# A change to a kernel

A Trainium2 kernel in raw Bass for eight cores. Each change is traced through the code before it is run; then its result is given, and at the end why.

## The inputs

From the reference program:

~~~python
D_MODEL = 1024
BATCH = 1
SEQ = 2048
DEPTH = 1
MEM_LEN = 256
EXPAND = 2
D_MIX = EXPAND * D_MODEL
D_CONV = 3 * D_MIX // 8
D_GMLP = 3 * D_MIX // 8
D_XATT = D_MIX - D_CONV - D_GMLP
N_XHEADS = 4
XHEAD_DIM = D_XATT // N_XHEADS
CONV_WIDTH = 31
N_CONV_GROUPS = D_CONV // 128
CHUNK = 128
GMLP_HEAD = 128
N_GMLP_HEADS = D_GMLP // GMLP_HEAD
ALPHA = (2.0 * DEPTH) ** 0.25
BETA = (8.0 * DEPTH) ** -0.25
LN_EPS = 1e-5
D_IN_PROJ = 3 * D_CONV + 3 * D_GMLP + 2 * D_XATT
kernel_name = "hybrid_conv_gmlp_memxattn_deepnorm"
_drawn_inputs = setup_inputs
def setup_inputs(seed: int = 0) -> dict:
    key = jax.random.key(seed)
    ks = jax.random.split(key, 20)
    f32 = jnp.float32
    L = DEPTH
    nrm = lambda k, shp: jax.random.normal(k, shp, f32)
    return {
        "x": nrm(ks[0], (BATCH, SEQ, D_MODEL)),
        "mem": nrm(ks[1], (BATCH, MEM_LEN, D_MODEL)),
        "w_in": nrm(ks[2], (L, D_MODEL, D_IN_PROJ)) * D_MODEL ** -0.5,
        "b_in": 0.02 * nrm(ks[3], (L, D_IN_PROJ)),
        "conv_w": nrm(ks[4], (L, CONV_WIDTH, D_CONV)) * CONV_WIDTH ** -0.5,
        "conv_b": 0.02 * nrm(ks[5], (L, D_CONV)),
        "conv_ln_g": 1.0 + 0.05 * nrm(ks[6], (L, D_CONV)),
        "conv_ln_b": 0.02 * nrm(ks[7], (L, D_CONV)),
        "gmlp_ln_g": 1.0 + 0.05 * nrm(ks[8], (L, D_GMLP)),
        "gmlp_ln_b": 0.02 * nrm(ks[9], (L, D_GMLP)),
        "gmlp_ws": nrm(ks[10], (L, N_GMLP_HEADS, CHUNK, CHUNK)) * CHUNK ** -0.5,
        "gmlp_bs": 1.0 + 0.05 * nrm(ks[11], (L, N_GMLP_HEADS, CHUNK)),
        "w_kv": nrm(ks[12], (L, D_MODEL, 2 * D_XATT)) * D_MODEL ** -0.5,
        "b_kv": 0.02 * nrm(ks[13], (L, 2 * D_XATT)),
        "w_out": nrm(ks[14], (L, D_MIX, D_MODEL)) * (D_MIX ** -0.5) * BETA,
        "b_out": 0.02 * nrm(ks[15], (L, D_MODEL)),
        "ln_g": 1.0 + 0.05 * nrm(ks[16], (L, D_MODEL)),
        "ln_b": 0.02 * nrm(ks[17], (L, D_MODEL)),
    }
def setup_inputs(seed=0):
    import zlib
    import numpy as np
    out = dict(_drawn_inputs(seed))
    spreads = {}
    factors = {'mem': 3.901,
     'b_in': 8.0,
     'conv_b': 8.0,
     'conv_ln_g': 22.166,
     'conv_ln_b': 59.451,
     'gmlp_ln_g': 37.279,
     'gmlp_ln_b': 198.394,
     'gmlp_bs': 25.392,
     'w_kv': 3.712,
     'b_kv': 49.342,
     'b_out': 18.961,
     'ln_b': 2.881}
    for name, (base, spread) in spreads.items():
        noise = np.random.default_rng([zlib.crc32(name.encode()), seed]).standard_normal(out[name].shape)
        drawn = base * np.exp(spread * noise) if base else spread * noise
        out[name] = __import__('jax').numpy.asarray(drawn.astype(out[name].dtype))
    for name, factor in factors.items():
        out[name] = (out[name] * factor).astype(out[name].dtype)
    return out
~~~

## The kernel

This version passes the check below. Parts that the changes do not touch are left out, as marked.

~~~python
from contextlib import ExitStack
import numpy as np
import concourse.bass as bass
from concourse import mybir
P = 128
CORES = 8
HALO = 32
F32 = mybir.dt.float32
F32R = mybir.dt.float32r
ACT = mybir.ActivationFunctionType
ALU = mybir.AluOpType
AX = mybir.AxisListType
def panel_order(n_out):
    order = []
    for p in range(3):
        order += [("glu", p), ("a", p)]
    order += [("k", 0), ("k", 1), ("q", 0), ("q", 1), ("x_gate", 0), ("x_gate", 1), ("mem_v", 0), ("mem_v", 1)]
    for kind in ("v", "u", "gmlp_gate", "conv_gate"):
        order += [(kind, p) for p in range(3)]
    return order + [("out", n) for n in range(n_out)]
FIRST = {"a": 0, "glu": 6, "conv_gate": 12, "u": 18, "v": 24, "gmlp_gate": 30, "q": 36, "x_gate": 40}
FIRST_KV = {"k": 0, "mem_v": 4}
Y_FIRST = [12, 14, 6, 8, 10, 0, 2, 4]
def layer(nc, x, x_rows, mem, weights, columns, ws, bias_rows, out_rows, out):
    KD, XW = x.shape[1:]
    OWN, D = x_rows.shape
    MEM = mem.shape[2]
    NH = ws.shape[1]
    DC = NH * P
    NG = DC // P
    DX = bias_rows.shape[1] - 2 * DC
    NX = DX // P
    T = OWN // P
    MC = MEM // P
    HALF = 512
    LAST, _, PW = weights.shape
    PC = PW // KD
    N_OUT = (2 * DC + DX) // PC
    IN = LAST - N_OUT
    NC_IN = (6 * DC + 2 * DX) // P
    KV = 2 * NX
    NV = NC_IN + KV + 5 * NG
    TAPS = (columns.shape[1] - NV - 1) // NG
    ALPHA = 2.0 ** 0.25
    EPS = 1e-5
    SCALE = float(P) ** -0.5
    C2 = DC // 2
    KH = KD // 2
    assert NG == 6 and NH == 6 and NX == 4 and KD == 8 and T == 2 and MC == 2 and D == 2 * HALF
    assert TAPS - 1 <= HALO and XW == HALO + OWN and OWN == PC and MEM == PC and PW == 2 * D
    panels = panel_order(N_OUT)
    assert len(panels) == LAST
    first, y_first = FIRST, Y_FIRST
    GATES = 3
    WARM = 18
    LATE = 3
    side = {9: [("row_sum", 0)], 10: [("score", 0)], 11: [("score", 1)], 14: [("p_turn", 0)], 15: [("p_turn", 1)],
            16: [("attend", 0)], 17: [("attend", 1)], 21: [("mix", 0)], 22: [("mix", 1)], 23: [("mix", 2)],
            IN: [("c_turn", 0), ("c_turn", 1)], IN + 1: [("c_spread", 0)]}
    PAIR_USES = [s for j in sorted(side) for s in side[j]]
    use_of = {k: u for u, k in enumerate(PAIR_USES)}
    tap_ops = iter([(g, k) for g in range(NG) for k in range(TAPS + 1)])
    TAP_COUNTS = [9, 9, 9, 9, 9, 10, 10, 10, 9, 8, 9, 13, 12, 10, 9, 9, 11, 9, 8, 4, 4, 2]
    assert sum(TAP_COUNTS) == NG * (TAPS + 1)
    tap_plan = {2 + i: [next(tap_ops) for _ in range(n)] for i, n in enumerate(TAP_COUNTS)}
    WR = 3
    PIECES = {0: (1, 1, 2, 2, 1, 1), 1: (2, 2, 2, 2), 2: (4, 4)}
    XQ = len(PIECES[0])
    pieces_of = lambda j: len(PIECES[j]) if j in PIECES else 1
    pieces_to = lambda j: sum(pieces_of(i) for i in range(j + 1))
    k_piece = lambda j, n: slice(sum(PIECES[j][:n]), sum(PIECES[j][:n + 1]))
    def piece(j, n, part="all"):
        k = k_piece(j, n) if j in PIECES else slice(0, KD)
        at, width = k.start * PC, (k.stop - k.start) * PC
        cut = at + (3 * width // 8 if j < 5 or j == LAST - 1 else 7 * width // 8 if j < IN else 6 * width // 8)
        return {"all": slice(at, at + width), "gpsimd": slice(at, cut), "vector": slice(cut, at + width)}[part]
    OUT_PARTS = [(t, slice(half * HALF, (half + 1) * HALF)) for t in range(T) for half in range(2)]
    APART = OUT_PARTS[1]
    QUARTER = HALF // 2
    LAST_QUARTERS = [slice(HALF + q * QUARTER, HALF + (q + 1) * QUARTER) for q in range(2)]
    ctx = ExitStack()
    with ctx:
        def sb(name, shape, dt=F32, where=ctx):
            return where.enter_context(nc.sbuf_tensor(name, shape, dt))
        def sem(name):
            return ctx.enter_context(nc.semaphore(name))
        PS = ctx.enter_context(nc.psum_tensor("banks", [P, 8, HALF], F32))
# ... lines 88 to 101 left out
        ident = sb("ident", [P, P])
# ... lines 103 to 108 left out
        N_LN = 3 * T
        bn = sb("bn", [P, N_LN, 4, 6])
        mv = sb("mean_var", [P, N_LN, 2])
        ve = sb("var_eps", [P, N_LN])
        rstd = sb("rstd", [P, N_LN])
# ... lines 114 to 121 left out
        ws_low = sb("ws_lower", [P, NH, P], F32, early)
        early.close()
        yp = sb("y_split", [P, N_OUT, 2, 2 * OWN], F32R)
        early = ExitStack()
        kt = sb("k_split", [P, 2, NX, MEM], F32R, early)
        early.close()
        mixed = sb("mix_scaled", [P, 2, 2, T, P])
        gated = sb("gate_tmp", [P, GATES, 2, OWN])
        early = ExitStack()
        x_hi = sb("x_hi", [P, KD, XW], F32R, early)
        x_lo = sb("x_lo", [P, KD, XW], F32R, early)
        early.close()
        out_bc = sb("out_rows", [P, 3, D])
# ... lines 135 to 142 left out
        vec_col = lambda k, c: cols[:, NC_IN + KV + k * NG + c:NC_IN + KV + k * NG + c + 1]
        CONV_B, CONV_G, CONV_BETA, GMLP_G, GMLP_BETA = range(5)
# ... lines 145 to 148 left out
        PAIR = 2 * 2 * MC * OWN
        p_part = lambda part, p: qpv[:, p * PAIR + part * PAIR // 2:p * PAIR + (part + 1) * PAIR // 2].rearrange(
            "p (h c s) -> p h c s", h=2, c=MC)
        q_part = lambda part, hd: qpv[:, PAIR + (hd * 2 + part) * OWN:PAIR + (hd * 2 + part + 1) * OWN]
        v_part = lambda part, t: qpv[:, (part * T + t) * DC:(part * T + t + 1) * DC]
        y_part = lambda part, n: yp[:, n, part, :].rearrange("p (c s) -> p c s", c=2)
        y_pair = lambda n: y[:, y_first[n]:y_first[n] + 2, :]
        c_norm = h[:, :, 0:OWN]
        def pair_of(kind, i):
            p = use_of[(kind, i)] % 2
            return PS[:, 2 * p:2 * p + 2, :]
        def bank_of(j, c=0):
            if j < 6:
                return PS[:, 4 + (2 * j + c) % 3, 0:XW]
            return PS[:, 4 + (j - 6) % 3, :].rearrange("p (c s) -> p c s", c=2)
        out_bank = lambda t, half: PS[:, ((6, 4), (5, 7))[t][half], :]
        quarter_bank = lambda q: out_bank(0, q)[:, 0:QUARTER]
        acc = [PS[:, 7, k * OWN:(k + 1) * OWN] for k in range(2)]
        mix_sums = lambda p: pair_of("mix", p).rearrange("p a (t n s) -> p a t n s", t=T, n=2)
        x_landed = [sem(f"x{n}_landed") for n in range(XQ)]
        mem_landed, rows_landed = sem("memory_landed"), sem("residual_landed")
        w_landed = [sem(f"w_landed{s}") for s in range(WR)]
        piece_landed = {(j, n): sem(f"panel{j}_piece{n}_landed") for j in PIECES for n in range(pieces_of(j))}
        cols_landed, ws_landed = sem("columns_landed"), sem("ws_landed")
        bias_landed, out_rows_landed = sem("bias_rows_landed"), sem("out_rows_landed")
        stored = sem("out_stored")
# ... lines 175 to 187 left out
        vm_added, vm_hi, vm_split = sem("memory_v_biased"), sem("memory_v_hi"), sem("memory_v_split")
        v_added, v_ready = sem("v_biased"), sem("v_ready")
        ln_stats, ln_mean, ln_var, ln_rstd = sem("ln_stats"), sem("ln_mean_var"), sem("ln_var_eps"), sem("ln_rstd")
        v_normed, vn_hi = sem("v_normed"), sem("v_norm_hi")
        vn_split = [sem("v_norm_split_by_gpsimd"), sem("v_norm_split_by_vector")]
        u_ready, gg_ready, gate_ready = sem("u_ready"), sem("gmlp_gate_ready"), sem("conv_gate_ready")
        mix_done, mix_scaled, mix_gated = sem("mixed"), sem("mix_scaled"), sem("mix_times_u")
        scored, max_ready, nmax_ready = sem("scored"), sem("score_max_ready"), sem("neg_max_ready")
        exp_done, inv_ready = sem("exp_done"), sem("inv_sums_ready")
        p_ready = sem("probs_ready")
        p_turned, p_hi, p_split = sem("probs_turned"), sem("probs_hi"), sem("probs_split")
        pv_done, attended = sem("pv_done"), sem("attended")
        c_turned, c_widened, c_spread = sem("conv_turned"), sem("conv_moments_wide"), sem("conv_moments_spread")
        c_centred, c_normed, c_act = sem("conv_centred"), sem("conv_normed"), sem("conv_activated")
        gate_used = sem("gate_tmp_used")
        y_hi_ready, y_split = sem("y_hi_ready"), sem("y_split_ready")
# ... lines 204 to 206 left out
        LN_V, LN_C, LN_O = 0, T, 2 * T
        STATS_V, STATS_C = 3 * T, 3 * T + 2 * T
        def landed(j, n):
            if j in PIECES:
                return piece_landed[j, n], 16
            return w_landed[j % WR], 16 * sum(i not in PIECES for i in range(j % WR, j + 1, WR))
        def bank_released(j):
            kind, p = panels[j]
            return {"glu": (sig_ready, 2 * (p + 1)), "a": (h_raw, 2 * (p + 1)), "k": (k_split, 2 * (p + 1)),
                    "q": (q_split, 2 * (p + 1)), "x_gate": (x_gate_ready, 2 * (p + 1)), "mem_v": (vm_added, p + 1),
                    "v": (v_added, p + 1), "u": (u_ready, 2 * (p + 1)), "gmlp_gate": (gg_ready, 2 * (p + 1)),
                    "conv_gate": (gate_ready, 2 * (p + 1))}[kind]
        def chunk_released(n):
            kind, p = panels[n // 2]
            return (sig_ready if kind == "glu" else h_raw), 2 * p + n % 2 + 1
        def pair_released(u):
            kind, i = PAIR_USES[u]
            return {"row_sum": (bias_ready, NH), "score": (exp_done, i + 1), "p_turn": (p_split, i + 1),
                    "attend": (attended, i + 1), "mix": (mix_scaled, 4 * (i + 1)),
                    "c_turn": (ln_stats, STATS_V + 2 * (i + 1)), "c_spread": (c_normed, 1)}[kind]
        def y_final(n):
            return (attended, n + 1) if n < 2 else (gate_used, n - 1)
        block = ctx.enter_context(nc.Block())
        @block.sync
        def _(sp):
            def load_piece(j, n):
                e = piece(j, n)
                sp.dma_start(wstage[:, j % WR, e], weights[j][:, e]).then_inc(landed(j, n)[0], 16)
            def load_w(j):
                if j >= WR:
                    sp.wait_ge(w_lo_pool, pieces_to(j - WR))
                    sp.wait_ge(w_lo_dve, pieces_to(j - WR))
                for n in range(pieces_of(j)):
                    load_piece(j, n)
# ... lines 241 to 263 left out
            for n, (t, e) in enumerate(OUT_PARTS):
                if (t, e) == APART:
                    sp.wait_ge(apart_done, 1)
                else:
                    sp.wait_ge(ln_done, sum(part != APART for part in OUT_PARTS[:n + 1]))
                sp.dma_start(out[t * P:(t + 1) * P, e], rows[:, t, e]).then_inc(stored, 16)
            sp.wait_ge(stored, len(OUT_PARTS) * 16)
        @block.tensor
        def _(pe):
            def product(dst, terms):
                for n, (w, v) in enumerate(terms):
                    m = pe.matmul(dst, w, v, start=(n == 0), stop=(n == len(terms) - 1))
                return m
            def three(w, v, steps):
                return [(w(a, k), v(b, k)) for k in range(steps) for a, b in ((0, 0), (0, 1), (1, 0))]
# ... lines 279 to 329 left out
            def side_stage(kind, i):
# ... lines 331 to 366 left out
                elif kind == "mix":
                    for split in vn_split:
                        pe.wait_ge(split, 1)
                    for c in range(2):
                        hd = 2 * i + c
                        for t in range(T):
                            m = product(mix_sums(i)[:, c, t, :, :],
                                        [(v_part(a, t)[:, hd * P:(hd + 1) * P], wst[:, :, hd, :]) for a in range(2)])
                    m.then_inc(mix_done, 1)
                elif kind == "c_turn":
                    pe.wait_ge(conv_summed, NG)
                    for c in range(NG):
                        m = pe.transpose(dst[:, c // 3, c % 3 * P:(c % 3 + 1) * P],
                                         c_norm[:, c, i * P:(i + 1) * P], ident[:])
                    m.then_inc(c_turned, 1)
                elif kind == "c_spread":
                    pe.wait_ge(c_widened, 2)
                    for n in range(2):
                        for t in range(T):
                            m = pe.transpose(dst[:, 0, (n * T + t) * P:(n * T + t + 1) * P], mixed[:, 0, n, t, :], ident[:])
                    m.then_inc(c_spread, 1)
            def project_out(n, t, e, d, first_n=0, last_n=N_OUT - 1):
                s = (IN + n) % WR
                panel = whl[:, s, :, :].rearrange("p h (c n) -> p h c n", c=2)
                for c in range(2):
                    yh, yl = (y_part(a, n)[:, c, t * P:(t + 1) * P] for a in range(2))
                    wh, wl = (panel[:, b, c, e] for b in range(2))
                    pe.matmul(d, yh, wh, start=(n == first_n and c == 0), stop=False)
                    pe.matmul(d, yh, wl, start=False, stop=False)
                    m = pe.matmul(d, yl, wh, start=False, stop=(n == last_n and c == 1))
                return m
            def project_half(n, t, half):
                last_n = N_OUT - LATE - 1 if (t, half) == (T - 1, 1) else N_OUT - 1
                return project_out(n, t, slice(half * HALF, (half + 1) * HALF), out_bank(t, half), last_n=last_n)
            def out_operands(n):
                pe.wait_ge(w_lo_pool, pieces_to(IN + n))
                pe.wait_ge(w_lo_dve, pieces_to(IN + n))
                pe.wait_ge(y_split, n + 1)
            pe.wait_ge(const_ready, 1)
            for n in range(WARM):
# ... lines 407 to 437 left out
        def _(act):
            def hi_piece(j, n):
                e = piece(j, n)
                act.wait_ge(*landed(j, n))
                act.copy(whl[:, j % WR, 0, e], wstage[:, j % WR, e]).then_inc(w_hi, 1)
            def weight_hi(j):
                if j >= WR:
                    act.wait_ge(panel_done, j - WR + 1)
                for n in range(pieces_of(j)):
                    hi_piece(j, n)
            def evacuate(j):
# ... lines 449 to 456 left out
                for c in range(2):
# ... lines 458 to 467 left out
                    if kind == "k":
                        act.activation(kt[:, 0, 2 * p + c, :], src, ACT.Identity, bias=bias).then_inc(k_hi, 1)
                    elif kind == "q":
                        act.activation(q_part(0, 2 * p + c), src, ACT.Identity, bias=bias).then_inc(q_hi, 1)
                    elif kind == "x_gate":
                        act.activation(y[:, 12 + 2 * p + c, :], src, ACT.Silu, bias=bias).then_inc(x_gate_ready, 1)
                    elif kind == "u":
                        act.activation(y[:, 6 + 2 * p + c, :], src, ACT.Gelu_apprx_tanh, bias=bias).then_inc(u_ready, 1)
                    elif kind == "gmlp_gate":
                        act.activation(gated[:, p, c, :], src, ACT.Silu, bias=bias).then_inc(gg_ready, 1)
                    else:
                        act.activation(y[:, 2 * p + c, :], src, ACT.Silu, bias=bias).then_inc(gate_ready, 1)
            def x_hi_piece(n):
                k = k_piece(0, n)
                act.wait_ge(x_landed[n], 16)
                act.copy(x_hi[:, k, :], x_stage[:, k, :]).then_inc(x_hi_ready, 1)
            def exponentials(i):
                act.wait_ge(nmax_ready, i + 1)
                for c in range(2):
                    for t in range(T):
                        hd = 2 * i + c
                        m = act.activation(probs[:, i, c * T + t, :], pair_of("score", i)[:, c, t * MEM:(t + 1) * MEM],
                                           ACT.Exp, bias=nmx[:, hd, t:t + 1], scale=SCALE, accum_out=sums[:, hd, t:t + 1])
                m.then_inc(exp_done, 1)
            def normalise_probs(i):
                act.wait_ge(inv_ready, i + 1)
                for n in range(2 * T):
                    hd, t = 2 * i + n // T, n % T
                    m = act.activation(probs[:, i, n, :], probs[:, i, n, :], ACT.Identity, scale=inv[:, hd, t:t + 1])
                m.then_inc(p_ready, 1)
            def memory_v_hi(p):
                act.wait_ge(vm_added, p + 1)
                act.copy(vm[:, 0, :, p * PC:(p + 1) * PC], vm_full(p)).then_inc(vm_hi, 1)
            def probs_hi(i):
                act.wait_ge(p_turned, i + 1)
                act.copy(p_part(0, i), pair_of("p_turn", i).rearrange("p h (c s) -> p h c s", c=MC)).then_inc(p_hi, 1)
            def v_norm_hi(t):
                act.wait_ge(v_normed, t + 1)
                act.wait_ge(pv_done, 2)
                act.copy(v_part(0, t), v_act[:, t, :]).then_inc(vn_hi, 1)
            def y_hi(n):
                act.wait_ge(*y_final(n))
                act.copy(y_part(0, n), y_pair(n)).then_inc(y_hi_ready, 1)
            def conv_silu(p):
                act.wait_ge(c_normed, 1)
                act.wait_ge(gate_used, p + 1)
                for c in range(2):
                    g = 2 * p + c
                    act.activation(gated[:, p, c, :], c_norm[:, g, :], ACT.Silu, bias=vec_col(CONV_BETA, g),
                                   scale=vec_col(CONV_G, g)).then_inc(c_act, 1)
            act.wait_ge(const_ready, 1)
            act.activation(primed[:], ones[:, 0:1].bitcast(F32), ACT.Sigmoid)
            for n in range(XQ):
                x_hi_piece(n)
                hi_piece(0, n)
# ... lines 523 to 527 left out
            for j in range(IN):
# ... lines 529 to 537 left out
                if j == 2:
                    act.wait_ge(mem_landed, 16)
                    for k in (slice(0, KH), slice(KH, KD)):
                        act.copy(mem_parts[:, 0, k, :], mem_stage[:, k, :]).then_inc(mem_hi, 1)
                elif j == 6:
                    act.wait_ge(msk, 1)
                    act.copy(wst[:, 0, :, :], ws_low[:]).then_inc(ws_hi, 1)
                elif j == 11:
                    exponentials(0)
# ... lines 547 to 553 left out
                    y_hi(0)
                elif j == 18:
                    y_hi(1)
                elif j == 19:
                    for t in range(T):
                        v_norm_hi(t)
                elif j in (24, 25):
                    y_hi(j - 22)
            y_hi(4)
            weight_hi(IN + WR)
            weight_hi(IN + WR + 1)
            conv_silu(0)
            conv_silu(1)
            y_hi(5)
# ... lines 568 to 576 left out
            act.activation(rows[:, t, e], rows[:, t, e], ACT.Identity,
                           scale=rstd[:, LN_O + t:LN_O + t + 1]).then_inc(apart_scaled, 1)
        @block.gpsimd
        def _(pool):
            def weight_lo(j):
                for n in range(pieces_of(j)):
                    e = piece(j, n, "gpsimd")
                    pool.wait_ge(w_hi, pieces_to(j - 1) + n + 1)
                    pool.tensor_tensor(whl[:, j % WR, 1, e], wstage[:, j % WR, e], whl[:, j % WR, 0, e].bitcast(F32),
                                       ALU.subtract).then_inc(w_lo_pool, 1)
            def inv_std(count, n, width):
                pool.wait_ge(ln_var, count)
                pool.tensor_tensor(rstd[:, n:n + width], ve[:, n:n + width], neg_half[:, 0:width], ALU.pow).then_inc(ln_rstd, 1)
            pool.memset(ident[:], 0.0).then_inc(idr, 1)
            pool.memset(neg_half[:], -0.5)
            pool.wait_ge(idr, 1)
            pool.affine_select(out=ident[:], in_=ident[:], compare_op=ALU.not_equal, fill=1.0, base=0,
                               pattern=[[-1, P]], channel_multiplier=1).then_inc(idr, 1)
            for j in range(WR):
                weight_lo(j)
            for j in range(IN):
                if j == 3:
                    pool.wait_ge(mem_hi, 1)
                    pool.tensor_tensor(mem_parts[:, 1, 0:KH, :], mem_stage[:, 0:KH, :], mem_parts[:, 0, 0:KH, :].bitcast(F32),
                                       ALU.subtract).then_inc(mem_split[0], 1)
                weight_lo(j + WR)
                if j == 5:
                    pool.wait_ge(ws_landed, 16)
                    pool.affine_select(out=ws_low[:], in_=ws_nat[:], compare_op=ALU.is_ge, fill=0.0, base=0,
                                       pattern=[[0, NH], [1, P]], channel_multiplier=-1).then_inc(msk, 1)
                elif j == 7:
                    pool.wait_ge(ws_hi, 1)
                    pool.tensor_tensor(wst[:, 1, :, :], ws_low[:], wst[:, 0, :, :].bitcast(F32), ALU.subtract).then_inc(ws_split, 1)
                elif j in (12, 13):
                    p = j - 12
                    pool.wait_ge(vm_hi, p + 1)
                    e = slice(p * PC, (p + 1) * PC)
                    pool.tensor_tensor(vm[:, 1, :, e], vm_full(p), vm[:, 0, :, e].bitcast(F32),
                                       ALU.subtract).then_inc(vm_split, 1)
                elif j == 18:
                    inv_std(1, LN_V, T)
                elif j == 19:
                    pool.wait_ge(vn_hi, 1)
                    pool.tensor_tensor(v_part(1, 0), v_act[:, 0, :], v_part(0, 0).bitcast(F32),
                                       ALU.subtract).then_inc(vn_split[0], 1)
                elif 21 <= j < 24:
                    p = j - 21
                    pool.wait_ge(mix_scaled, 4 * (p + 1))
                    pool.wait_ge(u_ready, 2 * (p + 1))
                    u = y[:, 6 + 2 * p:8 + 2 * p, :]
                    pool.tensor_tensor(u, mixed[:, p % 2].rearrange("p c t s -> p c (t s)"), u, ALU.mult).then_inc(mix_gated, 1)
                elif j == 25:
                    inv_std(2, LN_C, T)
            for j in range(IN + WR, LAST):
                weight_lo(j)
            for t in range(T):
                inv_std(3 + t, LN_O + t, 1)
                if t == APART[0]:
                    e = APART[1]
                    pool.wait_ge(apart_scaled, 1)
                    pool.tensor_tensor(rows[:, t, e], rows[:, t, e], lnb_bc[:, e], ALU.add).then_inc(apart_done, 1)
        @block.vector
        def _(dve):
            def lo_piece(j, n):
                e = piece(j, n, "vector")
                dve.wait_ge(w_hi, pieces_to(j - 1) + n + 1)
                dve.tensor_tensor(whl[:, j % WR, 1, e], wstage[:, j % WR, e], whl[:, j % WR, 0, e].bitcast(F32),
                                  ALU.subtract).then_inc(w_lo_dve, 1)
            def weight_lo(j):
                for n in range(pieces_of(j)):
                    lo_piece(j, n)
            def x_lo_piece(n):
                k = k_piece(0, n)
                dve.wait_ge(x_hi_ready, n + 1)
                dve.tensor_tensor(x_lo[:, k, :], x_stage[:, k, :], x_hi[:, k, :].bitcast(F32), ALU.subtract).then_inc(x_split, 1)
            def evacuate(j):
                kind, p = panels[j]
                if kind == "a":
                    for c in range(2):
                        g = 2 * p + c
                        dve.wait_ge(*((half_done, j + 1) if c == 0 else (panel_done, j + 1)))
                        dve.wait_ge(sig_ready, g + 1)
                        dve.scalar_tensor_tensor(h[:, g, :], bank_of(j, c), b_in_col(first["a"] + g), sig(p)[:, c, :],
                                                 ALU.add, ALU.mult).then_inc(h_raw, 1)
                    dve.wait_ge(h_raw, 2 * (p + 1))
                    old = h[:, 2 * p:2 * p + 2, 0:HALO]
                    dve.tensor_scalar(old, old, keep_col, None, ALU.mult).then_inc(h_ready, 1)
                elif kind in ("k", "q"):
                    hi, split = (k_hi, k_split) if kind == "k" else (q_hi, q_split)
                    dve.wait_ge(hi, 2 * (p + 1))
                    for c in range(2):
# ... lines 668 to 672 left out
                        dve.scalar_tensor_tensor(part(1), bank_of(j)[:, c, :], bias, part(0).bitcast(F32),
                                                 ALU.add, ALU.subtract).then_inc(split, 1)
                elif kind == "mem_v":
                    dve.wait_ge(panel_done, j + 1)
                    dve.wait_ge(bias_landed, 16)
                    dve.tensor_tensor(vm_full(p), bank_of(j), bmv_bc[:, p * PC:(p + 1) * PC].rearrange(
                        "p (o e) -> p o e", o=1).to_broadcast([P, MC, PC]), ALU.add).then_inc(vm_added, 1)
                elif kind == "v":
                    dve.wait_ge(panel_done, j + 1)
                    dve.wait_ge(vm_split, 2)
                    dve.tensor_tensor(v_act[:, :, p * PC:(p + 1) * PC], bank_of(j), bv_bc[:, p * PC:(p + 1) * PC].rearrange(
                        "p (o e) -> p o e", o=1).to_broadcast([P, T, PC]), ALU.add).then_inc(v_added, 1)
            def gmlp_gate(p):
                dve.wait_ge(gg_ready, 2 * (p + 1))
                dve.wait_ge(mix_gated, p + 1)
                y_p = y[:, 6 + 2 * p:8 + 2 * p, :]
                dve.tensor_tensor(y_p, y_p, gated[:, p], ALU.mult).then_inc(gate_used, 1)
            def tap(g, k):
                if k == TAPS:
                    dve.wait_ge(tap_done, TAPS * (g + 1))
                    dve.tensor_tensor(c_norm[:, g, :], acc[1], even_sum[:], ALU.add).then_inc(conv_summed, 1)
                    return
                src, w = h[:, g, HALO - TAPS + 1 + k:HALO - TAPS + 1 + k + OWN], cw[:, g, k:k + 1]
                if k == 0:
                    dve.wait_ge(h_ready, g // 2 + 1)
                    if g > 0:
                        dve.wait_ge(conv_summed, g)
                    dve.tensor_scalar(acc[0], src, w, vec_col(CONV_B, g), ALU.mult, ALU.add).then_inc(tap_done, 1)
                elif k == 1:
                    dve.tensor_scalar(acc[1], src, w, None, ALU.mult).then_inc(tap_done, 1)
                else:
                    dve.wait_ge(tap_done, TAPS * g + k - 1)
                    dve.scalar_tensor_tensor(even_sum[:] if k == TAPS - 1 else acc[k % 2], src, w, acc[k % 2],
                                             ALU.mult, ALU.add).then_inc(tap_done, 1)
            def moments(n, count, parts, stats):
                dve.wait_ge(ln_stats, stats)
                for t in range(T):
                    dve.bn_aggr(mv[:, n + t, :], bn[:, n + t, 0:parts, :]).then_inc(ln_mean, 1)
                dve.wait_ge(ln_mean, count)
                dve.tensor_scalar(ve[:, n:n + T], mv[:, n:n + T, 1], EPS, None, ALU.add).then_inc(ln_var, 1)
            def v_statistics(p):
                dve.wait_ge(v_ready, p + 1)
                for t in range(T):
                    dve.bn_stats(bn[:, LN_V + t, p, :], v_act[:, t, p * PC:(p + 1) * PC]).then_inc(ln_stats, 1)
            def score_max(i):
                dve.wait_ge(scored, i + 1)
                two = slice(2 * i, 2 * i + 2)
                dve.tensor_reduce(mx[:, two, :].rearrange("p h t -> p (h t)"),
                                  pair_of("score", i).rearrange("p a (t m) -> p (a t) m", t=T), AX.X, ALU.max).then_inc(max_ready, 1)
                dve.wait_ge(max_ready, i + 1)
                dve.tensor_scalar(nmx[:, two, :], mx[:, two, :], -SCALE, None, ALU.mult).then_inc(nmax_ready, 1)
            def inverse_sums(i):
                dve.wait_ge(exp_done, i + 1)
                dve.reciprocal(inv[:, 2 * i:2 * i + 2, :], sums[:, 2 * i:2 * i + 2, :]).then_inc(inv_ready, 1)
            def probs_lo(i):
                dve.wait_ge(p_hi, i + 1)
                dve.tensor_tensor(p_part(1, i), pair_of("p_turn", i).rearrange("p h (c s) -> p h c s", c=MC),
                                  p_part(0, i).bitcast(F32), ALU.subtract).then_inc(p_split, 1)
            def attention_gate(i):
                dve.wait_ge(pv_done, i + 1)
                dve.wait_ge(x_gate_ready, 2 * (i + 1))
                y_p = y[:, 12 + 2 * i:14 + 2 * i, :]
                dve.tensor_tensor(y_p, pair_of("attend", i)[:, 0, :].rearrange("p (c s) -> p c s", c=2), y_p,
                                  ALU.mult).then_inc(attended, 1)
            def mix_scale(p):
                dve.wait_ge(mix_done, p + 1)
                if p >= 2:
                    dve.wait_ge(mix_gated, p - 1)
                for n in range(2):
                    for c in range(2):
                        hd = 2 * p + c
                        dst = mixed[:, p % 2, c]
                        if n == 0:
                            dve.scalar_tensor_tensor(dst, mix_sums(p)[:, c, :, 0, :], vec_col(GMLP_G, hd),
                                                     mix_bias[:, hd:hd + 1, :].to_broadcast([P, T, P]),
                                                     ALU.mult, ALU.add).then_inc(mix_scaled, 1)
                        else:
                            dve.wait_ge(mix_scaled, 4 * p + c + 1)
                            dve.scalar_tensor_tensor(dst, mix_sums(p)[:, c, :, 1, :], vec_col(GMLP_G, hd), dst,
                                                     ALU.mult, ALU.add).then_inc(mix_scaled, 1)
            def y_lo(n):
                dve.wait_ge(y_hi_ready, n + 1)
                dve.tensor_tensor(y_part(1, n), y_pair(n), y_part(0, n).bitcast(F32), ALU.subtract).then_inc(y_split, 1)
            def conv_gate(p):
                dve.wait_ge(c_act, 2 * (p + 1))
                dve.wait_ge(gate_ready, 2 * (p + 1))
                y_p = y[:, 2 * p:2 * p + 2, :]
                dve.tensor_tensor(y_p, y_p, gated[:, p], ALU.mult).then_inc(gate_used, 1)
            dve.memset(ones[:].bitcast(F32), 1.0).then_inc(const_ready, 1)
            for n in range(XQ):
                x_lo_piece(n)
                lo_piece(0, n)
            for j in range(1, WR):
                weight_lo(j)
            dve.wait_ge(cols_landed, 16)
            for j in range(IN):
# ... lines 769 to 772 left out
                if j == 3:
                    dve.wait_ge(mem_hi, 2)
                    dve.tensor_tensor(mem_parts[:, 1, KH:KD, :], mem_stage[:, KH:KD, :], mem_parts[:, 0, KH:KD, :].bitcast(F32),
                                      ALU.subtract).then_inc(mem_split[1], 1)
                elif j in (10, 11):
                    score_max(j - 10)
                if j == 10:
                    dve.wait_ge(row_sum, 1)
                    dve.wait_ge(bias_landed, 16)
                    for hd in range(NH):
                        dve.scalar_tensor_tensor(mix_bias[:, hd, :],
                                                 pair_of("row_sum", 0)[:, hd // 3, hd % 3 * P:(hd % 3 + 1) * P],
                                                 vec_col(GMLP_BETA, hd), bs_bc[:, hd * P:(hd + 1) * P],
                                                 ALU.mult, ALU.add).then_inc(bias_ready, 1)
                elif j == 12:
                    inverse_sums(0)
# ... lines 789 to 801 left out
                elif j == 18:
                    y_lo(0)
                    dve.wait_ge(ln_rstd, 1)
                    for t in range(T):
                        dve.tensor_scalar(v_act[:, t, :], v_act[:, t, :], mv[:, LN_V + t, 0:1], rstd[:, LN_V + t:LN_V + t + 1],
                                          ALU.subtract, ALU.mult).then_inc(v_normed, 1)
                elif j == 19:
                    y_lo(1)
                    dve.wait_ge(vn_hi, 2)
                    dve.tensor_tensor(v_part(1, 1), v_act[:, 1, :], v_part(0, 1).bitcast(F32),
                                      ALU.subtract).then_inc(vn_split[1], 1)
                if 21 <= j < 24:
                    mix_scale(j - 21)
                if 22 <= j < 25:
                    gmlp_gate(j - 22)
                if j == 25:
                    y_lo(2)
                if j == 1:
                    weight_lo(WR)
                if j > 0:
                    weight_lo(j + WR)
                for g, k in taps[len(taps) // 2:]:
                    tap(g, k)
            y_lo(3)
            y_lo(4)
            for t in range(T):
                dve.wait_ge(c_turned, t + 1)
                for n in range(2):
                    dve.bn_stats(bn[:, LN_C + t, n, :], pair_of("c_turn", t)[:, n, 0:C2]).then_inc(ln_stats, 1)
            moments(LN_C, 2 * T, 2, STATS_C)
            dve.tensor_copy(mixed[:, 0, 0], mv[:, LN_C:LN_C + T, 0:1].to_broadcast([P, T, P])).then_inc(c_widened, 1)
            dve.wait_ge(ln_rstd, 2)
            dve.tensor_copy(mixed[:, 0, 1], rstd[:, LN_C:LN_C + T].rearrange("p (t o) -> p t o", o=1)
                            .to_broadcast([P, T, P])).then_inc(c_widened, 1)
            weight_lo(IN + WR)
            dve.wait_ge(c_spread, 1)
            spread = pair_of("c_spread", 0)[:, 0:1, :].rearrange("p o (n s) -> p o n s", n=2)
            dve.tensor_tensor(c_norm, c_norm, spread[:, :, 0, :].to_broadcast([P, NG, OWN]), ALU.subtract).then_inc(c_centred, 1)
            dve.wait_ge(c_centred, 1)
            dve.tensor_tensor(c_norm, c_norm, spread[:, :, 1, :].to_broadcast([P, NG, OWN]), ALU.mult).then_inc(c_normed, 1)
            weight_lo(IN + WR + 1)
            conv_gate(0)
# ... lines 844 to 851 left out
            for t in range(T):
                dve.scalar_tensor_tensor(rows[:, t, :], rows[:, t, :], ALPHA, bout_bc, ALU.mult, ALU.add).then_inc(res_ready, 1)
            for j in range(IN + WR + 3, LAST):
                weight_lo(j)
# ... lines 856 to 860 left out
            for t in range(T):
# ... lines 862 to 867 left out
                for part, (e, bank) in enumerate(parts):
                    dve.wait_ge(out_ready, 1 if t == 0 else part + 2)
                    if e == LAST_QUARTERS[0]:
                        dve.wait_ge(res_summed, 1)
# ... lines 872 to 877 left out
                dve.wait_ge(ln_stats, n_stats)
                dve.bn_aggr(mv[:, n, :], bn[:, n, 0:D // width, :]).then_inc(ln_mean, 1)
                dve.wait_ge(ln_mean, 2 * T + t + 1)
                dve.tensor_scalar(ve[:, n:n + 1], mv[:, n, 1:2], EPS, None, ALU.add).then_inc(ln_var, 1)
# ... lines 882 to 891 left out
def kernel(x, mem, w_in, b_in, conv_w, conv_b, conv_ln_g, conv_ln_b, gmlp_ln_g, gmlp_ln_b, gmlp_ws, gmlp_bs,
# ... lines 893 to 897 left out
    S, D = x.shape
    own = S // CORES
    DC, DX = conv_w.shape[1], w_kv.shape[1] // 2
    PC = 2 * P
    def k_first(v):
        return v.reshape(-1, P, v.shape[1]).transpose(1, 0, 2)
    def panel(kind, p):
        if kind == "out":
            return k_first(w_out[Y_FIRST[p] * P:Y_FIRST[p] * P + PC])
        w, c = (w_kv, FIRST_KV[kind]) if kind in FIRST_KV else (w_in, FIRST[kind])
        return k_first(w[:, c * P + p * PC:c * P + (p + 1) * PC])
# ... lines 909 to 933 left out
    args = [nc.dram_tensor(n, arrays[0][n].shape, mybir.dt.from_np(arrays[0][n].dtype), kind="ExternalInput").ap()
            for n in ("in_x", "in_x_rows", "in_mem", "in_weights", "in_columns", "in_ws", "in_bias_rows", "in_out_rows")]
    out = nc.dram_tensor("out_y", (own, D), F32, kind="ExternalOutput").ap()
# ... lines 937 to 940 left out
~~~

## The check

Each version is built for the chip and then run in the instruction-level simulator with its race detector on. The run must end, and the outputs must be finite and agree with the reference within bounds. A version can fail by a data race, a semaphore race, a deadlock, NaN or inf, wrong values, a read of memory that it has not written, or a refusal by the build. The simulator fills memory that was never written with NaN and refuses most reads of bytes that still belong to an earlier tile. The race detector takes semaphore waits and drains, with what follows from them, as order. Queue order serves between TensorE's matmuls and transposes, except in the row-tile case below; on another engine it does not order a compute instruction's write after an earlier compute instruction's read, whatever the distance. It also counts as data races, when nothing orders them, two engines on one PSUM bank and 32-partition quadrant, reads included; two matmuls from different row tiles of one tiling mode into one bank and quadrant; and two Pool instructions in which different Q7 cores both read or both write the same 16 partitions, the cores being counted from each operand's start partition. A wait on an engine's compute instruction covers its earlier compute instructions. Most reads of SBUF or PSUM bytes last written under another tensor's name are refused, padding included.

## Change 1, to the kernel above

~~~diff
--- before.py
+++ after.py
@@ -50,7 +50,7 @@
     assert TAPS - 1 <= HALO and XW == HALO + OWN and OWN == PC and MEM == PC and PW == 2 * D
     panels = panel_order(N_OUT)
     assert len(panels) == LAST
-    first, y_first = FIRST, Y_FIRST
+    first = FIRST
     GATES = 3
     WARM = 18
     LATE = 3
@@ -125,7 +125,7 @@
         early = ExitStack()
         kt = sb("k_split", [P, 2, NX, MEM], F32R, early)
         early.close()
-        mixed = sb("mix_scaled", [P, 2, 2, T, P])
+        wide = sb("conv_moments", [P, 2, T, P])
         gated = sb("gate_tmp", [P, GATES, 2, OWN])
         early = ExitStack()
         x_hi = sb("x_hi", [P, KD, XW], F32R, early)
@@ -152,7 +152,7 @@
         q_part = lambda part, hd: qpv[:, PAIR + (hd * 2 + part) * OWN:PAIR + (hd * 2 + part + 1) * OWN]
         v_part = lambda part, t: qpv[:, (part * T + t) * DC:(part * T + t + 1) * DC]
         y_part = lambda part, n: yp[:, n, part, :].rearrange("p (c s) -> p c s", c=2)
-        y_pair = lambda n: y[:, y_first[n]:y_first[n] + 2, :]
+        y_flat = lambda part, n: yp[:, n, part, :].rearrange("p (c t s) -> p c t s", c=2, t=T)
         c_norm = h[:, :, 0:OWN]
         def pair_of(kind, i):
             p = use_of[(kind, i)] % 2
@@ -165,6 +165,12 @@
         quarter_bank = lambda q: out_bank(0, q)[:, 0:QUARTER]
         acc = [PS[:, 7, k * OWN:(k + 1) * OWN] for k in range(2)]
         mix_sums = lambda p: pair_of("mix", p).rearrange("p a (t n s) -> p a t n s", t=T, n=2)
+        conv_out = lambda p: PS[:, (2, 3, 1)[p], :]
+        def y_bank(n):
+            if 2 <= n < 5:
+                return mix_sums(n - 2)[:, :, :, 0, :]
+            flat = pair_of("attend", n)[:, 0, :] if n < 2 else conv_out(n - 5)
+            return flat.rearrange("p (c t s) -> p c t s", c=2, t=T)
         x_landed = [sem(f"x{n}_landed") for n in range(XQ)]
         mem_landed, rows_landed = sem("memory_landed"), sem("residual_landed")
         w_landed = [sem(f"w_landed{s}") for s in range(WR)]
@@ -191,7 +197,7 @@
         v_normed, vn_hi = sem("v_normed"), sem("v_norm_hi")
         vn_split = [sem("v_norm_split_by_gpsimd"), sem("v_norm_split_by_vector")]
         u_ready, gg_ready, gate_ready = sem("u_ready"), sem("gmlp_gate_ready"), sem("conv_gate_ready")
-        mix_done, mix_scaled, mix_gated = sem("mixed"), sem("mix_scaled"), sem("mix_times_u")
+        mix_done, mix_scaled, u_gated = sem("mixed"), sem("mix_scaled"), sem("u_times_gate")
         scored, max_ready, nmax_ready = sem("scored"), sem("score_max_ready"), sem("neg_max_ready")
         exp_done, inv_ready = sem("exp_done"), sem("inv_sums_ready")
         p_ready = sem("probs_ready")
@@ -222,7 +228,7 @@
         def pair_released(u):
             kind, i = PAIR_USES[u]
             return {"row_sum": (bias_ready, NH), "score": (exp_done, i + 1), "p_turn": (p_split, i + 1),
-                    "attend": (attended, i + 1), "mix": (mix_scaled, 4 * (i + 1)),
+                    "attend": (y_split, i + 1), "mix": (y_split, i + 3),
                     "c_turn": (ln_stats, STATS_V + 2 * (i + 1)), "c_spread": (c_normed, 1)}[kind]
         def y_final(n):
             return (attended, n + 1) if n < 2 else (gate_used, n - 1)
@@ -383,7 +389,7 @@
                     pe.wait_ge(c_widened, 2)
                     for n in range(2):
                         for t in range(T):
-                            m = pe.transpose(dst[:, 0, (n * T + t) * P:(n * T + t + 1) * P], mixed[:, 0, n, t, :], ident[:])
+                            m = pe.transpose(dst[:, 0, (n * T + t) * P:(n * T + t + 1) * P], wide[:, n, t, :], ident[:])
                     m.then_inc(c_spread, 1)
             def project_out(n, t, e, d, first_n=0, last_n=N_OUT - 1):
                 s = (IN + n) % WR
@@ -507,13 +513,12 @@
                 act.copy(v_part(0, t), v_act[:, t, :]).then_inc(vn_hi, 1)
             def y_hi(n):
                 act.wait_ge(*y_final(n))
-                act.copy(y_part(0, n), y_pair(n)).then_inc(y_hi_ready, 1)
+                act.copy(y_flat(0, n), y_bank(n)).then_inc(y_hi_ready, 1)
             def conv_silu(p):
                 act.wait_ge(c_normed, 1)
-                act.wait_ge(gate_used, p + 1)
                 for c in range(2):
                     g = 2 * p + c
-                    act.activation(gated[:, p, c, :], c_norm[:, g, :], ACT.Silu, bias=vec_col(CONV_BETA, g),
+                    act.activation(conv_out(p)[:, c * OWN:(c + 1) * OWN], c_norm[:, g, :], ACT.Silu, bias=vec_col(CONV_BETA, g),
                                    scale=vec_col(CONV_G, g)).then_inc(c_act, 1)
             act.wait_ge(const_ready, 1)
             act.activation(primed[:], ones[:, 0:1].bitcast(F32), ACT.Sigmoid)
@@ -621,10 +626,10 @@
                                        ALU.subtract).then_inc(vn_split[0], 1)
                 elif 21 <= j < 24:
                     p = j - 21
-                    pool.wait_ge(mix_scaled, 4 * (p + 1))
+                    pool.wait_ge(gg_ready, 2 * (p + 1))
                     pool.wait_ge(u_ready, 2 * (p + 1))
                     u = y[:, 6 + 2 * p:8 + 2 * p, :]
-                    pool.tensor_tensor(u, mixed[:, p % 2].rearrange("p c t s -> p c (t s)"), u, ALU.mult).then_inc(mix_gated, 1)
+                    pool.tensor_tensor(u, gated[:, p], u, ALU.mult).then_inc(u_gated, 1)
                 elif j == 25:
                     inv_std(2, LN_C, T)
             for j in range(IN + WR, LAST):
@@ -683,10 +688,10 @@
                     dve.tensor_tensor(v_act[:, :, p * PC:(p + 1) * PC], bank_of(j), bv_bc[:, p * PC:(p + 1) * PC].rearrange(
                         "p (o e) -> p o e", o=1).to_broadcast([P, T, PC]), ALU.add).then_inc(v_added, 1)
             def gmlp_gate(p):
-                dve.wait_ge(gg_ready, 2 * (p + 1))
-                dve.wait_ge(mix_gated, p + 1)
-                y_p = y[:, 6 + 2 * p:8 + 2 * p, :]
-                dve.tensor_tensor(y_p, y_p, gated[:, p], ALU.mult).then_inc(gate_used, 1)
+                dve.wait_ge(u_gated, p + 1)
+                dve.wait_ge(mix_scaled, 4 * (p + 1))
+                u = y[:, 6 + 2 * p:8 + 2 * p, :].rearrange("p c (t s) -> p c t s", t=T)
+                dve.tensor_tensor(y_bank(p + 2), y_bank(p + 2), u, ALU.mult).then_inc(gate_used, 1)
             def tap(g, k):
                 if k == TAPS:
                     dve.wait_ge(tap_done, TAPS * (g + 1))
@@ -731,17 +736,14 @@
             def attention_gate(i):
                 dve.wait_ge(pv_done, i + 1)
                 dve.wait_ge(x_gate_ready, 2 * (i + 1))
-                y_p = y[:, 12 + 2 * i:14 + 2 * i, :]
-                dve.tensor_tensor(y_p, pair_of("attend", i)[:, 0, :].rearrange("p (c s) -> p c s", c=2), y_p,
-                                  ALU.mult).then_inc(attended, 1)
+                gate = y[:, 12 + 2 * i:14 + 2 * i, :].rearrange("p c (t s) -> p c t s", t=T)
+                dve.tensor_tensor(y_bank(i), y_bank(i), gate, ALU.mult).then_inc(attended, 1)
             def mix_scale(p):
                 dve.wait_ge(mix_done, p + 1)
-                if p >= 2:
-                    dve.wait_ge(mix_gated, p - 1)
                 for n in range(2):
                     for c in range(2):
                         hd = 2 * p + c
-                        dst = mixed[:, p % 2, c]
+                        dst = y_bank(p + 2)[:, c]
                         if n == 0:
                             dve.scalar_tensor_tensor(dst, mix_sums(p)[:, c, :, 0, :], vec_col(GMLP_G, hd),
                                                      mix_bias[:, hd:hd + 1, :].to_broadcast([P, T, P]),
@@ -752,12 +754,12 @@
                                                      ALU.mult, ALU.add).then_inc(mix_scaled, 1)
             def y_lo(n):
                 dve.wait_ge(y_hi_ready, n + 1)
-                dve.tensor_tensor(y_part(1, n), y_pair(n), y_part(0, n).bitcast(F32), ALU.subtract).then_inc(y_split, 1)
+                dve.tensor_tensor(y_flat(1, n), y_bank(n), y_flat(0, n).bitcast(F32), ALU.subtract).then_inc(y_split, 1)
             def conv_gate(p):
                 dve.wait_ge(c_act, 2 * (p + 1))
                 dve.wait_ge(gate_ready, 2 * (p + 1))
-                y_p = y[:, 2 * p:2 * p + 2, :]
-                dve.tensor_tensor(y_p, y_p, gated[:, p], ALU.mult).then_inc(gate_used, 1)
+                gate = y[:, 2 * p:2 * p + 2, :].rearrange("p c (t s) -> p c t s", t=T)
+                dve.tensor_tensor(y_bank(p + 5), y_bank(p + 5), gate, ALU.mult).then_inc(gate_used, 1)
             dve.memset(ones[:].bitcast(F32), 1.0).then_inc(const_ready, 1)
             for n in range(XQ):
                 x_lo_piece(n)
@@ -829,9 +831,9 @@
                 for n in range(2):
                     dve.bn_stats(bn[:, LN_C + t, n, :], pair_of("c_turn", t)[:, n, 0:C2]).then_inc(ln_stats, 1)
             moments(LN_C, 2 * T, 2, STATS_C)
-            dve.tensor_copy(mixed[:, 0, 0], mv[:, LN_C:LN_C + T, 0:1].to_broadcast([P, T, P])).then_inc(c_widened, 1)
+            dve.tensor_copy(wide[:, 0], mv[:, LN_C:LN_C + T, 0:1].to_broadcast([P, T, P])).then_inc(c_widened, 1)
             dve.wait_ge(ln_rstd, 2)
-            dve.tensor_copy(mixed[:, 0, 1], rstd[:, LN_C:LN_C + T].rearrange("p (t o) -> p t o", o=1)
+            dve.tensor_copy(wide[:, 1], rstd[:, LN_C:LN_C + T].rearrange("p (t o) -> p t o", o=1)
                             .to_broadcast([P, T, P])).then_inc(c_widened, 1)
             weight_lo(IN + WR)
             dve.wait_ge(c_spread, 1)
~~~

### Trace

1. The diff, hunk by hunk.
 - `first = FIRST`: `y_first` goes.
 - SBUF `mixed` [P,2,2,T,P] (4096 B per partition) becomes `wide` [P,2,T,P] (2048 B).
 - `y_pair` (SBUF) goes; `y_flat` views `yp`. New `conv_out(p)` is banks 2, 3, 1, and `y_bank(n)` is a PSUM view.
 - `mix_gated` becomes `u_gated`.
 - `pair_released`: attend i goes from `attended` i+1 to `y_split` i+1; mix i goes from `mix_scaled` 4(i+1) to `y_split` i+3.
 - `c_spread` transposes `wide`.
 - `y_hi`/`y_lo` read `y_bank`; `conv_silu` writes PSUM and loses a `gate_used` wait.
 - Pool multiplies `gated` by u, waiting `gg_ready` and `u_ready`.
 - `gmlp_gate`, `attention_gate` and `conv_gate` work in place in PSUM. `mix_scale` writes PSUM and loses its `mix_gated` wait.

2. Bank table. IN = 6+8+12 = 26. `PAIR_USES` in order: row_sum 0, score 1 and 2, p_turn 3 and 4, attend0 5, attend1 6, mix0 7, mix1 8, mix2 9, c_turn0 10, c_turn1 11, c_spread 12. Odd uses take pair 1 (banks 2, 3), even uses pair 0 (banks 0, 1). So attend0, mix0, mix2 and c_turn1 share banks 2 and 3; attend1, mix1, c_turn0 and c_spread share 0 and 1.

3. SBUF. `k_split` takes 2·4·256·4 = 8192 B and is closed; `wide` (2048) plus `gated` (6144) then cover exactly those bytes. Could a `gated` write overtake a read of `kt`? `gated` is first written when panel 20 is evacuated, on the engine that ran `exponentials`, whose `nmax_ready` follows `scored` from the score matmuls. `wide` is written twice by Vector before `c_widened` 2, which `c_spread` waits for. No space is lost.

4. Pool hunk. Operands `gated[:, p]` and `u` are both SBUF, legal for GpSimd. `gg_ready` 2(p+1) and `u_ready` 2(p+1) cover both writers. `gmlp_gate` waits `u_gated` p+1 before reading u. The removed `mix_scaled` wait reappears in `gmlp_gate`.

5. `conv_silu` lost `gate_used` p+1, which guarded reuse of `gated`. It now writes banks 2, 3 and 1 after `c_normed`. Vector has by then read both c_turn pairs: `bn_stats` on them precede `moments`, the c_spread data, and `c_normed`. The wait on `c_normed` covers Vector's earlier instructions. c_spread uses bank 0 only. Closed for the printed part.

6. Two PSUM inputs? In `mix_scale`, n=1, the call is `scalar_tensor_tensor(dst, mix_sums(p)[:, c, :, 1, :], vec_col(...), dst, ...)` with `dst = y_bank(p + 2)[:, c]`. `y_bank` for 2 ≤ n < 5 is `mix_sums(n - 2)[:, :, :, 0, :]`, so in0 and in1 are both PSUM tensors, in the same bank. The Trainium skill's PSUM page states that a VectorE instruction may take at most one tensor input from PSUM; given two, the second reads as zeros with no error reported. The old `dst` was SBUF. This is a real fault: the normalised-v term with bias would be lost on silicon. Whether the build refuses the operands is not stated. The other new operations (`gmlp_gate`, `attention_gate`, `conv_gate`, `y_lo`) have one PSUM input and one SBUF input each.

7. Release of attend pairs. mix0 (use 7, panel 21) reuses attend0's pair and needs `y_split` 1. Vector runs `y_lo(0)` at j == 18, before any mix_scale; it waits `y_hi_ready` 1 from `y_hi(0)`, which waits `attended` 1. mix1 (use 8) needs `y_split` 2, from `y_lo(1)` at j == 19. Both arrive before j = 21. These two turns are fine.

8. Release of the mix pairs, middle trip. mix2 (use 9, `side` at 23) reuses mix0's banks 2 and 3, whose release is now `"mix": (y_split, i + 3)`, that is `y_split` ≥ 3. Which instruction supplies the third increment? `y_lo` alone printed increments it: `y_lo(0)` at 18, `y_lo(1)` at 19, and `if j == 25: y_lo(2)`. The diff leaves that place alone.

9. Vector's own order. At j = 23 it reaches `if 21 <= j < 24: mix_scale(j - 21)`, whose first line is `dve.wait_ge(mix_done, p + 1)` with p = 2, so `mix_done` ≥ 3. That third increment is `m.then_inc(mix_done, 1)` of mix2 on the Tensor engine. mix2 must hold for `y_split` 3; `y_lo(2)` stands two trips later on the same Vector queue, behind the blocked wait. Formerly the release was `mix_scaled` 4, supplied by `mix_scale(0)` at j = 21, so no cycle existed.

10. Could another path break the cycle? ACT's `y_hi(2)` at j = 24 can only raise `y_hi_ready`; it does not raise `y_split`. Unprinted Vector lines around 18 and before `evacuate` could call something else, but `y_lo(2)` is printed at 25 and `gate_used` 1 first exists after `gmlp_gate(0)` at j = 22, so no earlier split of y pair 2 could occur before j = 22. The head of `side_stage`, where the pair wait is taken, is left out; `pair_released` is the printed release rule for exactly that reuse. Were no wait taken there, mix2 would overwrite mix0's gated result before its split at j = 25, so the version would still fail.

11. Later turns, briefly. c_turn0 needs `y_split` 4 and c_turn1 needs 5, from `y_lo(3)` and `y_lo(4)` placed before the `c_turned` waits; those would be in order. `y_final(5)` is `gate_used` 4, three gmlp increments plus `conv_gate(0)`. Consistent.

12. Ranking. The Vector/Tensor cycle at mix2 is independent of timing: Vector waits `mix_done` 3, Tensor waits `y_split` 3, and its supplier is behind Vector's wait. The two-PSUM-input fault of step 6 happens earlier in execution, at mix0, but gives only wrong values, and the run never reaches its outputs to compare them. A build refusal of that instruction is possible yet unsupported. The forecast is that the run stops in deadlock around panel 23.

Verdict before the run: it deadlocks (chance of passing: 3 in 100).

### Result

The version was refused by the build.

~~~text
AssertionError: scalar_tensor_tensor: in0 and in1 cannot both be in PSUM; an instruction reads at most one non-scalar input from PSUM (copy one to SBUF first)
  line 939, in kernel: layer(nc, *args, out)
  line 643, in layer: @block.vector
  line 816, in _: mix_scale(j - 21)
  line 753, in mix_scale: dve.scalar_tensor_tensor(dst, mix_sums(p)[:, c, :, 1, :], vec_col(GMLP_G, hd), dst,
~~~

## Trying a fix

Step 6 holds: the refusal at line 753 is `mix_scale`, whose `dst` and `mix_sums` are both PSUM inputs. `wide` can carry the SBUF partial, given a wait before reuse. Steps 8 and 9 hold too: `y_hi(2)` and `y_lo(2)` must precede `mix` 2.

~~~diff
--- before.py
+++ after.py
@@ -563,6 +563,8 @@
                     for t in range(T):
                         v_norm_hi(t)
-                elif j in (24, 25):
-                    y_hi(j - 22)
+                elif j == 22:
+                    y_hi(2)
+                elif j == 25:
+                    y_hi(3)
             y_hi(4)
             weight_hi(IN + WR)
@@ -741,15 +743,16 @@
             def mix_scale(p):
                 dve.wait_ge(mix_done, p + 1)
+                if p > 0:
+                    dve.wait_ge(mix_scaled, 4 * p)
                 for n in range(2):
                     for c in range(2):
                         hd = 2 * p + c
-                        dst = y_bank(p + 2)[:, c]
                         if n == 0:
-                            dve.scalar_tensor_tensor(dst, mix_sums(p)[:, c, :, 0, :], vec_col(GMLP_G, hd),
+                            dve.scalar_tensor_tensor(wide[:, c], mix_sums(p)[:, c, :, 0, :], vec_col(GMLP_G, hd),
                                                      mix_bias[:, hd:hd + 1, :].to_broadcast([P, T, P]),
                                                      ALU.mult, ALU.add).then_inc(mix_scaled, 1)
                         else:
                             dve.wait_ge(mix_scaled, 4 * p + c + 1)
-                            dve.scalar_tensor_tensor(dst, mix_sums(p)[:, c, :, 1, :], vec_col(GMLP_G, hd), dst,
+                            dve.scalar_tensor_tensor(y_bank(p + 2)[:, c], mix_sums(p)[:, c, :, 1, :], vec_col(GMLP_G, hd), wide[:, c],
                                                      ALU.mult, ALU.add).then_inc(mix_scaled, 1)
             def y_lo(n):
@@ -813,10 +816,10 @@
                     dve.tensor_tensor(v_part(1, 1), v_act[:, 1, :], v_part(0, 1).bitcast(F32),
                                       ALU.subtract).then_inc(vn_split[1], 1)
+                if j == 23:
+                    y_lo(2)
                 if 21 <= j < 24:
                     mix_scale(j - 21)
                 if 22 <= j < 25:
                     gmlp_gate(j - 22)
-                if j == 25:
-                    y_lo(2)
                 if j == 1:
                     weight_lo(WR)
~~~

Each `mix_scale` call now has one PSUM tensor input, and `mix_scaled` 4p orders reuse of `wide`. `gate_used` 1 comes from Vector's trip 22, so `y_hi(2)` in ACT's trip 22 and `y_lo(2)` before `mix_scale(2)` can supply `y_split` 3. The risk is the earlier write to `y_split` storage, whose overlaid tensors are partly unprinted, and the left-out order of side stages and panels. Both seem likely to be harmless. Chance of passing: 83 in 100.

The patched version passed the check.

The run confirms the two mends together; the version was not run on a chip. The patch removes the fault that the build reported, and it also removes the cycle of steps 8 and 9, which exists only if the left-out head of `side_stage` takes the pair wait. No run tested the cycle, the moved `y_hi(2)` and `y_lo(2)`, or the `mix_scaled` wait alone. The change's aim is kept. `wide` now serves twice, and the new wait puts one pair's last reads of it before the next pair's writes. A separate scratch tensor, reused across pairs, would need that order too.

## Why change 1 failed

The deciding rule is that one VectorE instruction takes at most one non-scalar input from PSUM. The Trainium skill's PSUM page states it, and the builder asserts it. Before the change the running sum was `mixed[:, p % 2, c]` in SBUF, so the second call had one PSUM input.

The second fault was never reached by the refused build. Its rule is that the supplier of a count must not stand behind a wait that needs that count. Formerly `mix_scaled` 4 released the banks at `mix_scale(0)`, and the result for y pair 2 lay in SBUF, so `y_lo(2)` could come after `mix_scale(2)`. That the pair wait is taken in `side_stage` is likely, since its head is left out.

On a chip. The build refuses this version, so no program exists and nothing reaches a chip.

The trace in hindsight. Step 6 found the cause, with the right call quoted. The weakness is in its close, "Whether the build refuses the operands is not stated", and in step 12, which put the refusal aside as "possible yet unsupported" and ranked the deadlock first. Step 12 is also wrong that the operand fault "gives only wrong values": the builder refuses the instruction. A build check precedes every simulated instruction, and the check's text lists "a refusal by the build". A certain breach of a printed operand rule deserved rank above any run-time stop.

Steps 8 and 9 name a second fault, which no run showed. The cycle holds if the unprinted head of `side_stage` takes the `pair_released` wait. The patched version ran to its end with `y_hi(2)` and `y_lo(2)` moved ahead of that point, which agrees with the reading but does not prove it, since the moves were not tested alone.

The other branch in step 10, an overwrite of mix0's result if no wait is taken, stays not run.

To carry over. When an SBUF scratch tensor becomes a PSUM view, count the PSUM tensor inputs of every VectorE instruction that reads it; a second one breaks an operand rule that the builder here asserts, before any order of waits can matter.
